# A change to a kernel

A Trainium2 kernel in Tile for eight cores. Each change is traced through the code before it is run; then its result is given, and at the end why.

## The inputs

From the reference program:

~~~python
D_MODEL = 1024
BATCH = 1
SEQ = 512
DEPTH = 2
N_MIXERS = 2
PLE_DIM = 256
ATT_HEADS = 16
ATT_HEAD_DIM = 64
ATT_WIDTH = ATT_HEADS * ATT_HEAD_DIM
QUERY_BLOCK = 128
REC_HEADS = 8
REC_KEY_DIM = 128
REC_VAL_DIM = 128
REC_WIDTH = REC_HEADS * REC_KEY_DIM
REC_VWIDTH = REC_HEADS * REC_VAL_DIM
CHUNK = 64
N_ATT_LAYERS = (DEPTH + 1) // 2
N_REC_LAYERS = DEPTH // 2
EPS = 1e-6
DEPTH_2 = 1
HEAD_DIM = 64
N_HEADS_A = 8
N_HEADS_B = 8
WIDTH_A = N_HEADS_A * HEAD_DIM
WIDTH_B = N_HEADS_B * HEAD_DIM
ROPE_DIM = HEAD_DIM // 4
ROPE_THETA = 500000.0
IDX_HEADS = 8
IDX_DIM = 64
TOPK_MAX = 256
BLOCK_Q = 128
D_FF = 4 * D_MODEL
IN_SPLITS = (WIDTH_A, WIDTH_A, WIDTH_A,
             WIDTH_B, WIDTH_B, WIDTH_B,
             IDX_HEADS * IDX_DIM, IDX_DIM,
             IDX_HEADS,
             D_MODEL, D_MODEL)
IN_COLS = sum(IN_SPLITS)
_drawn_inputs = setup_float32
def setup_float32(seed=0):
    out = dict(first_inputs(seed))
    for name, value in second_inputs(seed + 1).items():
        if name != "x":
            out[name + "_2"] = value
    return out
def setup_float32(seed=0):
    import zlib
    import numpy as np
    out = dict(_drawn_inputs(seed))
    spreads = {}
    factors = {'b_ada_2': 4.807, 'g_post_mix_2': 3.677, 'g_pre_ffn_2': 3.712, 'g_post_ffn_2': 3.82}
    for name, (base, spread) in spreads.items():
        noise = np.random.default_rng([zlib.crc32(name.encode()), seed]).standard_normal(out[name].shape)
        drawn = base * np.exp(spread * noise) if base else spread * noise
        out[name] = __import__('jax').numpy.asarray(drawn.astype(out[name].dtype))
    for name, factor in factors.items():
        out[name] = (out[name] * factor).astype(out[name].dtype)
    return out
def setup_inputs():
    return {k: jnp.asarray(v).astype(jnp.bfloat16) for k, v in setup_float32(0).items()}
~~~

## The kernel

This version passes the check below. Parts that the changes do not touch are left out, as marked.

~~~python
import math
import numpy as np
import ml_dtypes
import concourse.bass as bass
from concourse import mybir
BF = mybir.dt.bfloat16
F32 = mybir.dt.float32
H16 = mybir.dt.float16
ALU = mybir.AluOpType
ACT = mybir.ActivationFunctionType
AX = mybir.AxisListType
ALL = ("core_a", "core_b", "hbm")
# ... lines 13 to 24 left out
def host_consts():
# ... lines 26 to 32 left out
    blocks["strict01"] = (p < f) * 1.0
# ... lines 34 to 83 left out
class Coll:
    def __init__(self, tc, shared, sems):
        self.ctx = tc.collective(replica_groups=GROUPS, shared_outs=shared, sems=sems)
        self.cc = self.ctx.__enter__()
        self.i = 0
    def send(self, dst, src, repeat=None, rearrange=None, acquire=None):
        sem = self.cc.sems[self.i]
        self.i += 1
        kw = {"repeat": repeat} if repeat else {"rearrange": rearrange}
        inc = self.cc.remote_dma_broadcast_einops(dst, src, remote_sem=sem, **kw)
        return (sem, inc, [dst if acquire is None else acquire])
    def close(self, waits):
        for sem, inc, acq in waits:
            self.cc.wait_inc(sem, inc, acquire=acq)
        self.ctx.__exit__(None, None, None)
class Kern:
# ... lines 100 to 113 left out
    def bank(self, b, shape=(128, 512), dt=F32):
        return self.ps.tile(list(shape), dt, name=self.nm(f"b{b}"), tag=f"b{b}")
    def tmp(self, shape, dt, tag, bufs=None):
        return self.tp.tile(list(shape), dt, name=self.nm(tag), tag=tag, bufs=bufs)
    def act_t(self, shape, dt, name, tag=None):
        return self.ap.tile(list(shape), dt, name=self.nm(name), tag=tag or name)
# ... lines 120 to 155 left out
    def warm(self, n, bank=7):
        t = self.bank(bank)
        for _ in range(n):
            self.nc.tensor.matmul(t[:], lhsT=self.C["ident"], rhs=self.t16[:, 0:512], start=True, stop=True)
    def rstd_of(self, cols, bank, extra=None):
# ... lines 161 to 188 left out
    def norm_T_dg(self, u16, r, banks, name):
        nc = self.nc
        dg = self.tmp([128, 128], H16, "dg")
        nc.vector.tensor_scalar(dg[:], self.C["ident"], r[:], None, ALU.mult)
        uT = self.act_t([128, 8, 64], H16, name, tag="uT")
        for h in range(2):
            pt = self.bank(banks[h], (128, 4, 64))
            for j in range(4):
                nc.tensor.matmul(pt[:, j], lhsT=u16[:, j * 128:(j + 1) * 128], rhs=dg[:, h * 64:(h + 1) * 64], start=True, stop=True)
            if h == 0:
                nc.vector.tensor_copy(uT[:, 0:4, :], pt[:])
            else:
                e = nc.scalar.copy(uT[:, 4:8, :], pt[:])
        return uT, e
    def start(self):
# ... lines 204 to 215 left out
        nc.scalar.preload_act_table_set("natural_log_exp_and_others")
        for a in range(1, 4):
            self.ld(self.xf[:, a], xv[:, a])
        self.C = {k: self.t16[:, o:o + w] for k, (o, w) in off.items()}
# ... lines 220 to 239 left out
    def norm0(self):
# ... lines 241 to 254 left out
        def dg_mm(a):
            dg = self.tmp([128, 128], H16, "dg")
            nc.vector.tensor_scalar(dg[:], self.C["ident"], r[:, a:a + 1], None, ALU.mult)
# ... lines 258 to 262 left out
        def rst(a):
            c = slice(a, a + 1)
# ... lines 265 to 291 left out
    def softmax_front(self, S, n, last=None):
        nc = self.nc
        nm = self.tmp([128, 1], F32, "nmax", bufs=4)
        nc.vector.tensor_reduce(nm[:], S[:, 0:n], AX.X, ALU.max, negate=True)
        P = self.tmp([128, 512], H16, "P", bufs=3)
        den = self.tmp([128, 1], F32, "den", bufs=4)
        nc.scalar.activation(P[:, 0:n], S[:, 0:n], ACT.Exp, bias=nm[:], accum_out=den[:])
        return P, den
    def softmax_mid(self, P, den, nb, bank):
        nc = self.nc
        rden = self.tmp([128, 1], F32, "rden", bufs=4)
        nc.vector.reciprocal(rden[:], den[:])
        dg = self.tmp([128, 128], H16, "dg")
        nc.vector.tensor_scalar(dg[:], self.C["ident"], rden[:], None, ALU.mult)
        pt = self.bank(bank, (128, 4, 128))
        for kb in range(nb):
            nc.tensor.matmul(pt[:, kb, :], lhsT=P[:, kb * 128:(kb + 1) * 128], rhs=dg[:], start=True, stop=True)
        return pt
    def softmax_evac(self, pt, nb, on_act=True):
        PT = self.tmp([128, 4, 128], H16, "PT", bufs=3)
        if on_act:
            self.nc.scalar.copy(PT[:, 0:nb, :], pt[:, 0:nb, :])
        else:
            self.nc.vector.tensor_copy(PT[:, 0:nb, :], pt[:, 0:nb, :])
        return PT
    def plain_T(self, src16, bank, name, tag):
        nc = self.nc
        pt = self.bank(bank, (128, 4, 2, 64), H16)
        for j in range(4):
            nc.tensor.transpose(pt[:, j], src16[:, j * 128:(j + 1) * 128], self.C["ident"])
        hT = self.act_t([128, 8, 64], H16, name, tag=tag)
        nc.vector.tensor_copy(hT[:, 0:4, :], pt[:, :, 0, :])
        nc.scalar.copy(hT[:, 4:8, :], pt[:, :, 1, :])
# ... lines 325 to 331 left out
    def ple_pre(self, pn, w, b1, b2):
# ... lines 333 to 335 left out
        pt = self.bank(b1, (128, 2, 64), H16)
        for k in range(2):
            nc.tensor.transpose(pt[:, k, :], ph[:, k * 128:(k + 1) * 128], self.C["ident"][0:64, 0:64])
        pT = self.tmp([128, 2, 64], H16, "pT", bufs=1)
        nc.vector.tensor_copy(pT[:], pt[:])
        ps = self.bank(b2)
        self.pairs(ps, lambda k: pT[:, k, :], lambda k, h: w[:, k, h * 512:(h + 1) * 512], range(2))
        pp = self.act_t([128, 512], F32, "pp")
        nc.scalar.mul(pp[:], ps[:], 0.5)
        return pp
    def post(self, yT, wo, wg, gpost, pp, h, hTp, gpre, name, mid=None, mid2=None):
# ... lines 347 to 350 left out
        py = self.bank(1)
# ... lines 352 to 358 left out
        for e in range(2):
            sl = slice(e * 256, e * 256 + 256)
            nc.vector.tensor_tensor(t16[:, sl], py[:, sl], gpost[:, sl], ALU.mult)
            pt = self.bank(2 + e, (128, 2, 2, 64), H16)
            for j in range(2):
                nc.tensor.transpose(pt[:, j], t16[:, (2 * e + j) * 128:(2 * e + j + 1) * 128], self.C["ident"])
            pts.append(pt)
# ... lines 366 to 369 left out
        nc.scalar.copy(hT[:, :, 2:4, :], pts[1][:].rearrange("p j h t -> p h j t"))
# ... lines 371 to 376 left out
        nc.scalar.copy(hg[:], ph[:])
# ... lines 378 to 389 left out
        S = [slice(0, 256), slice(256, 512)]
        for e in range(2):
            self.stt(pre[:, S[e]], pg[:, S[e]], r[:], hg[:, S[e]], ALU.mult, ALU.add)
            nc.scalar.activation(th[:, S[e]], pre[:, S[e]], ACT.Tanh, scale=0.5)
        for e in range(2):
            self.stt(t2[:, S[e]], th[:, S[e]], 1.0, pp[:, S[e]], ALU.add, ALU.mult)
        for e in range(2):
            nc.vector.tensor_tensor(h2[:, S[e]], h1[:, S[e]], t2[:, S[e]], ALU.add)
            s = self.tmp([128, 1], F32, "ss2", bufs=4)
            self.sumsq(h2[:, S[e]], s[:])
            sss.append(s[:])
        for e in range(2):
            if gpre is not None:
                nc.vector.tensor_tensor(u16[:, S[e]], h2[:, S[e]], gpre[:, S[e]], ALU.mult)
            else:
                nc.vector.tensor_copy(u16[:, S[e]], h2[:, S[e]])
# ... lines 406 to 409 left out
    def fox(self, U):
        nc, C = self.nc, self.C
        w = self.w0
        pf, pq, pk, pv, pg = self.bank(0), self.bank(1), self.bank(2), self.bank(4, (128, 4, 128)), self.bank(3)
        self.proj_T(U, lambda k: self.w0f[:, k, :], pf, 2)
        self.proj_T(U, lambda k: w[:, 0, k, :], pq)
# ... lines 416 to 420 left out
        nc.scalar.activation(a[:], a[:], ACT.Exp, scale=-1.0)
        nc.scalar.activation(a[:], a[:], ACT.Ln, bias=1.0)
        qz = self.qz
        nc.scalar.mul(qz[0][0:64, :], pq[0:64, :], 0.125)
        cs = self.tmp([2, 512], F32, "g2", bufs=1)
        nc.vector.tensor_tensor_scan(cs[:], m[:], a[:], 0.0, ALU.add, ALU.subtract)
        nc.scalar.mul(qz[1][64:128, :], pq[64:128, :], 0.125)
        kT = self.act_t([128, 512], H16, "kT")
        nc.scalar.copy(kT[:], pk[:])
# ... lines 430 to 432 left out
        nc.scalar.preload_act_table_set("exp_and_others")
        units = [(i, hd) for i in (3, 2, 1, 0) for hd in range(2)]
        Sb = [5, 6, 1, 2]
        Ss, fr, pt, PT = {}, {}, {}, {}
        def emit_S(t):
            i, hd = units[t]
            n = (i + 1) * 128
            S = Ss[t] = self.bank(Sb[t % 4])
            nc.tensor.matmul(S[:, 0:n], lhsT=qz[hd][:, i * 128:n], rhs=kT[:, 0:n], start=True, stop=False)
            nc.tensor.matmul(S[:, i * 128:n], lhsT=C["ident"], rhs=C["diagneg"], start=False, stop=False)
            nc.tensor.matmul(S[:, 0:n], lhsT=C["negsel"][:, hd * 128:(hd + 1) * 128], rhs=caug[:, 0:n], start=False, stop=True)
# ... lines 444 to 446 left out
        vN = self.act_t([128, 4, 128], H16, "vN")
        gs = self.act_t([128, 512], F32, "gs")
        po = [None, None]
        for t in range(11):
            if t < 8:
                fr[t] = self.softmax_front(Ss[t], (units[t][0] + 1) * 128)
            if 0 <= t - 1 < 8:
                pt[t - 1] = self.softmax_mid(*fr[t - 1], units[t - 1][0] + 1, (7, 0)[t % 2])
            if t == 2:
                nc.vector.tensor_copy(vN[:], pv[:])
            if 3 <= t + 3 < 8 and t + 3 > 2:
                emit_S(t + 3)
            if 0 <= t - 2 < 8:
                PT[t - 2] = self.softmax_evac(pt[t - 2], units[t - 2][0] + 1, on_act=(t % 2 == 1))
            if t < 4:
                self.proj_T(U, lambda k: w[:, 3, k, :], pg, ks=[2 * t, 2 * t + 1])
            if t == 4:
                th = self.tmp([128, 512], F32, "th", bufs=2)
                nc.scalar.activation(th[:], pg[:], ACT.Tanh, scale=0.5)
                self.stt(gs[:], th[:], 1.0, pg[:], ALU.add, ALU.mult)
            if t >= 3:
# ... lines 468 to 474 left out
                for kb in range(i + 1):
                    nc.tensor.matmul(po[i // 2][b:b + 64, o:o + 128], lhsT=vN[:, kb, b:b + 64], rhs=PT[t - 3][:, kb, :], start=(kb == 0), stop=(kb == i))
        return po, gs
    def hgrn(self, U):
        nc, C = self.nc, self.C
        w = self.w1
        pf, pq, pg, pi = self.bank(0), self.bank(1), self.bank(2), self.bank(3, (128, 4, 128))
        lo, hi = range(4), range(4, 8)
        wj = lambda j: (lambda k: w[:, j, k, :])
        self.proj_T(U, wj(1), pf, ks=lo)
        self.proj_T(U, wj(0), pq, ks=lo)
        self.proj_T(U, wj(1), pf, ks=hi)
        self.proj_T(U, wj(0), pq, ks=hi)
        self.proj_N(U, wj(2), pi)
        self.proj_T(U, wj(3), pg)
        H = [slice(0, 256), slice(256, 512)]
# ... lines 491 to 505 left out
        A, V = nc.scalar, nc.vector
        for e in range(2):
            A.activation(ef[:, H[e]], pf[:, H[e]], ACT.Exp, scale=-1.0)
            V.tensor_scalar(ef[:, H[e]], ef[:, H[e]], E40, None, ALU.min)
        for e in range(2):
            A.activation(l1[:, H[e]], ef[:, H[e]], ACT.Ln, scale=self.lb1[:], bias=1.0)
            A.activation(l2[:, H[e]], ef[:, H[e]], ACT.Ln, bias=1.0)
        dr = self.tmp([128, 7], F32, "dr", bufs=1)
        D = self.tmp([128, 7], F32, "D", bufs=1)
        for e in range(2):
            V.tensor_tensor_scan(Bf[:, H[e]], l1[:, H[e]], l2[:, H[e]], 0.0 if e == 0 else Bf[:, 255:256], ALU.add, ALU.subtract)
            a = slice(4 * e, 4 * e + 4)
            V.tensor_tensor(d[:, a], B[:, a], B[:, a, 31:32].broadcast_to([128, 4, 64]), ALU.subtract)
            A.activation(sg[:, H[e]], l2[:, H[e]], ACT.Exp, scale=-1.0)
            nc.gpsimd.tensor_scalar(kk[:, H[e]], sg[:, H[e]], self.nlb[:], self.plb[:], ALU.mult, ALU.add)
        for e in range(2):
            A.activation(em[:, H[e]], df[:, H[e]], ACT.Exp, scale=-1.0)
            A.activation(ep[:, H[e]], df[:, H[e]], ACT.Exp)
        V.tensor_tensor(dr[:], B[:, 1:8, 31], B[:, 0:7, 31], ALU.subtract)
        A.activation(D[:], dr[:], ACT.Exp)
        A.copy(iN[:], pi[:])
        eg = self.tmp([128, 512], F32, "g0", bufs=1)
        A.activation(eg[:], pg[:], ACT.Exp, scale=-1.0)
# ... lines 529 to 536 left out
        def kd_t(e):
            self.stt(kd[:, H[e]], em[:, H[e]], E80, kk[:, H[e]], ALU.min, ALU.mult)
# ... lines 539 to 541 left out
        def qd_s(e):
            self.stt(qd[:, H[e]], ep[:, H[e]], E80, pq[:, H[e]], ALU.min, ALU.mult)
# ... lines 544 to 551 left out
        def state(c):
            z = pz[c % 2][:, c // 2, :]
            t = self.tmp([128, 128], F32, "T")
            if c == 0:
                V.tensor_copy(t[:], z)
# ... lines 557 to 562 left out
        V.tensor_copy(kN[:, 0:2, :], pts[0][:])
        zz(range(4))
        kd_t(1)
        A.copy(kN[:, 2:4, :], pts[1][:])
# ... lines 567 to 569 left out
        V.tensor_scalar(eg[:], eg[:], E40, None, ALU.min)
        def mask(e, q):
            b = q * 64
            V.tensor_tensor(sT[b:b + 64, 2 * e:2 * e + 2, q, :], psc[e][b:b + 64, :, q, :], C["causT"][b:b + 64].unsqueeze(1).broadcast_to([64, 2, 64]), ALU.mult)
# ... lines 574 to 579 left out
        for c in range(7):
# ... lines 581 to 584 left out
            if c == 3:
                A.activation(eg[:], eg[:], ACT.Exp, scale=-1.0)
# ... lines 587 to 590 left out
            if c == 5:
                A.activation(o2[:, H[0]], pos[0][:].rearrange("p a b -> p (a b)"), ACT.Square)
            if c == 6:
                pm[0] = self.bank(5, (128, 256))
                nc.tensor.matmul(pm[0][:], lhsT=C["ones128"], rhs=o2[:, H[0]], start=True, stop=True)
# ... lines 596 to 602 left out
        V.tensor_tensor(og[:, H[0]], gs[:, H[0]], pos[0][:].rearrange("p a b -> p (a b)"), ALU.mult)
        A.activation(o2[:, H[1]], pos[1][:].rearrange("p a b -> p (a b)"), ACT.Square)
        pm[1] = self.bank(6, (128, 256))
        nc.tensor.matmul(pm[1][:], lhsT=C["ones128"], rhs=o2[:, H[1]], start=True, stop=True)
        self.warm(7, 2)
        A.activation(rs[0][:], rs[0][:], ACT.Exp, scale=-0.5)
        V.tensor_tensor(og[:, H[1]], gs[:, H[1]], pos[1][:].rearrange("p a b -> p (a b)"), ALU.mult)
        A.activation(rs[1][:], pm[1][:], ACT.Ln, bias=self.eps[:])
        A.activation(rs[1][:], rs[1][:], ACT.Exp, scale=-0.5)
        for e in range(2):
            last = V.tensor_tensor(y[:, H[e]], rs[e][:], og[:, H[e]], ALU.mult)
# ... lines 614 to 629 left out
    def ada_act(self):
        nc = self.nc
        th = self.const([128, 8], F32, "cth")
        nc.scalar.activation(th[:], self.cT[:], ACT.Tanh, scale=0.5)
# ... lines 634 to 640 left out
        nc.scalar.activation(tl[:], dl[:], ACT.Tanh, scale=0.5)
# ... lines 642 to 671 left out
    def ada_bc(self, banks):
        nc, pss = self.nc, []
        self.gbc = []
        for v, b in zip(self.gav, banks):
            ps = self.bank(b)
            for k in range(8):
                h, jj = k // 4, k % 4
                nc.tensor.matmul(ps[h * 64:(h + 1) * 64, jj * 128:(jj + 1) * 128], lhsT=v[:, k:k + 1].broadcast_to([128, 64]), rhs=self.C["ident"], start=True, stop=True)
# ... lines 680 to 686 left out
    def norm_mod_T(self, u16, r, G, sh, banks, name, pos=range(8)):
        nc = self.nc
        dg = self.tmp([128, 128], H16, "dg")
        nc.vector.tensor_scalar(dg[:], self.C["ident"], r[:], None, ALU.mult)
# ... lines 691 to 695 left out
        for k in (0, 1, 4, 5):
            nc.vector.tensor_scalar(uT[:, pos[k], :], pts[0][:, k % 4, k // 4, :], G[:, k:k + 1], sh[:, k:k + 1], ALU.mult, ALU.add)
        for k in (2, 3, 6, 7):
            e = nc.scalar.activation(uT[:, pos[k], :], pts[1][:, k % 4 - 2, k // 4, :], ACT.Identity, bias=sh[:, k:k + 1], scale=G[:, k:k + 1])
        return uT, e
    def rope(self, eng, src, out, n, m, tag):
        rn = self.rope_n[0:n]
        sh = [n, m, 8]
        cosb = rn[:, 0:8].unsqueeze(1).broadcast_to(sh)
        sinb = rn[:, 8:16].unsqueeze(1).broadcast_to(sh)
        x1, x2 = src[:, :, 0:8], src[:, :, 8:16]
        tt = [self.tmp(sh, F32, f"{tag}{j}", bufs=1) for j in range(4)]
        eng.tensor_tensor(tt[0][:], x1, cosb, ALU.mult)
        eng.tensor_tensor(tt[1][:], x2, sinb, ALU.mult)
        eng.tensor_tensor(tt[2][:], x2, cosb, ALU.mult)
        eng.tensor_tensor(tt[3][:], x1, sinb, ALU.mult)
        eng.tensor_tensor(out[:, :, 0:8], tt[0][:], tt[1][:], ALU.subtract)
        eng.tensor_tensor(out[:, :, 8:16], tt[2][:], tt[3][:], ALU.add)
    def indexer(self, uT, c, wqk):
        nc, C = self.nc, self.C
        A, V, P = nc.scalar, nc.vector, nc.tensor
        w = self.w2i
        pk, pw = self.bank(1, (64, 64)), self.bank(3, (128, 4))
        pq = [self.bank(2, (64, 4, 64)), self.bank(5, (64, 4, 64))]
        KO = (0, 1, 4, 5, 2, 3, 6, 7)
        for n, k in enumerate(KO):
            P.matmul(pk[:], lhsT=uT[:, k, :], rhs=w[:, k, 512:576], start=(n == 0), stop=(n == 7))
        def pqm(e, ks):
            for k in ks:
                P.matmul(pq[e][:].rearrange("p h d -> p (h d)"), lhsT=uT[:, k, :], rhs=w[:, k, e * 256:e * 256 + 256], start=(k == 0), stop=(k == 7))
        pqm(0, range(8))
        pqm(1, range(4))
        kq = self.act_t([64, 1, 64], H16, "kq")
        kf = self.tmp([64, 1, 16], F32, "kf", bufs=1)
        V.tensor_copy(kf[:, 0, :], pk[:, 0:16])
        V.tensor_copy(kq[:, 0, :], pk[:])
        self.rope(V, kf, kq, 64, 1, "ka")
        ptk = self.bank(0, (64, 64), H16)
        P.transpose(ptk[:], kq[:, 0, :], C["ident"][0:64, 0:64])
        pqm(1, range(4, 8))
        wv = w[:, :, 576:584].rearrange("p k (m e) -> p k e m", e=2)
        for e in range(2):
            for k in range(8):
                P.matmul(pw[e * 64:(e + 1) * 64, :], lhsT=uT[:, k, :], rhs=wv[:, k, e, :], start=(k == 0), stop=(k == 7))
        qk = self.act_t([64, 8, 64], H16, "qk")
        kTo = self.act_t([64, 64], H16, "kTo")
        qfs = [self.tmp([64, 4, 16], F32, f"qf{e}", bufs=1) for e in range(2)]
# ... lines 743 to 763 stand in the diff
        for m in range(4):
            V.tensor_scalar(wd[:, m], C["j64"].unsqueeze(1).broadcast_to([128, 2, 64]), wi[:, m:m + 1], None, ALU.mult)
        self.ada_bc_out(1)
        akq = self.act_t([128, 8, 64], H16, "akq", tag="kT")
        qfA = self.tmp([128, 8, 16], F32, "qfA", bufs=1)
        A.copy(akq[:], pA[:].rearrange("p (h d) -> p h d", h=8))
        A.copy(qfA[:], pA[:].rearrange("p (h d) -> p h d", h=8)[:, :, 0:16])
        self.rope(nc.gpsimd, qfA, akq, 128, 8, "rA")
        return qkT, wd, wk, ev, akq
    def scores(self, qkT, wd, bproj, at):
        nc = self.nc
        R = self.act_t([128, 4, 512], H16, "relR")
        kiT = self.kiT
        for m in range(4):
            ps = self.bank((0, 7, 2, 3)[m])
            nc.tensor.matmul(ps[:], lhsT=qkT[:, 2 * m:2 * m + 2, :], rhs=kiT[:].rearrange("p r f -> p (r f)"), start=True, stop=True)
            if m % 2:
                nc.scalar.activation(R[:, m, :], ps[:], ACT.Relu)
            else:
                nc.vector.tensor_scalar(R[:, m, :], ps[:], 0.0, None, ALU.max)
        bproj(range(4))
        raw, pis = self.bank(1), self.bank(4)
        for o in (raw, pis):
            for m in range(4):
                nc.tensor.matmul(o[:], lhsT=wd[:, m].rearrange("p a b -> p (a b)"), rhs=R[:, m, :], start=(m == 0), stop=(m == 3 and o is raw))
        nc.tensor.matmul(pis[:], lhsT=self.identb[:], rhs=self.caus[:], start=False, stop=True)
        bproj(range(4, 8))
        at()
        isc = self.act_t([128, 512], F32, "isc", tag="gs")
        nc.scalar.copy(isc[:], pis[:])
        mx = self.tmp([128, 1], F32, "mx", bufs=1)
        mn = self.tmp([128, 1], F32, "mn", bufs=1)
        nc.vector.tensor_reduce(mx[:], raw[:], AX.X, ALU.max)
        nc.vector.tensor_reduce(mn[:], raw[:], AX.X, ALU.min)
        rng = self.tmp([128, 1], F32, "rng", bufs=1)
        nc.vector.tensor_tensor(rng[:], mx[:], mn[:], ALU.subtract)
        tab = self.tmp([128, 5 * ROUNDS], F32, "tktab2", bufs=1)
        nc.vector.tensor_scalar(tab[:], self.tk[:, 4:4 + 5 * ROUNDS], rng[:], None, ALU.mult)
        return isc, mn, tab
    def select(self, isc, lo, tab, bg, bank):
        nc = self.nc
        V = nc.vector
        sgn, tgt = self.tk[:, 0:2], self.tk[:, 2:4]
        j1 = self.tmp([128, 512], BF, "junk", bufs=1)
        j2 = self.tmp([128, 512], BF, "junk2", bufs=1)
        base = self.tmp([128, 2], F32, "tkbase", bufs=2)
        thr = self.tmp([128, 2], F32, "thr", bufs=2)
        self.stt(thr[:], sgn, lo[:], tab[:, 0:2], ALU.mult, ALU.add)
        pj = None
        for r in range(ROUNDS):
# ... lines 814 to 821 left out
            V.tensor_scalar(j1[:], isc[:], thr[:, 0:1], 0.0, ALU.is_ge, ALU.add, accum_out=cnt[:, 0:1])
            fl = self.tmp([128, 2], BF, "fl", bufs=2)
            V.tensor_tensor(fl[:], cnt[:], tgt, ALU.is_ge)
# ... lines 825 to 833 left out
        mask = self.act_t([64, 512], H16, "mask")
        V.tensor_scalar(mask[:], isc[0:64, :], nlo[0:64, :], NEG, ALU.is_lt, ALU.mult)
        return mask
    def build(self):
# ... lines 838 to 840 left out
        C = self.C
        G = nc.gpsimd
# ... lines 843 to 849 left out
        self.kiT = self.const([64, 8, 64], H16, "kiT")
# ... lines 851 to 866 left out
        G.memset(self.eps[:], 1e-6)
        for t in self.qz:
            G.memset(t[:], 0.0)
        G.memset(self.caug[:], 0.0)
        yT = self.act_t([128, 8, 64], H16, "yT", tag="yTa")
        c = Coll(tc, [yT[:]], 1)
        G.memset(self.sT[:], 0.0)
        G.memset(self.modmine[:], 0.0)
        x16 = self.tmp([128, 512], H16, "u16", bufs=1)
        nc.gpsimd.tensor_copy(x16[:], self.xs[:])
        nc.gpsimd.tensor_copy(self.identb[:], C["ident"])
        po, gs = self.fox(U0)
        y = self.act_t([128, 512], H16, "y", tag="y")
        for e in (1, 0):
            ev = self.stt(y[:, e * 256:(e + 1) * 256], po[e][:], 0.5, gs[:, e * 256:(e + 1) * 256], ALU.mult, ALU.mult)
        c.close([c.send(yT[:], y[:].rearrange("p (s f) -> p s f", s=8), rearrange="R p S f -> S p R f")])
        self.warm(2)
        hT0 = self.plain_T(x16, 1, "hT0", "hT0")
        self.warm(3)
        pp0 = self.ple_pre(pn0, wpr0, 5, 0)
        self.gate(ev)
        self.w1 = wp.tile([128, 4, 8, 128], BF, name="w1", tag="w1")
        wr = ins["rec_w_in"][0].rearrange("(k p) c -> p k c", p=128)
        gpre1 = self.bc_rows(ins["norm_pre"][1], "gpre", tag="gpre")
        for j in (1, 0, 2, 3):
            self.ld(self.w1[:, j], wr[:, :, bass.ds(pid * 128 + j * 1024, 128)])
        wgA = wp.tile([128, 8, 1024], BF, name="wgA", tag="wC")
        w2 = ins["w_in_2"][0].rearrange("(k p) c -> p k c", p=128)
        for s in range(4):
            self.ld(wgA[:, 2 * s:2 * s + 2, :], w2[:, 2 * s:2 * s + 2, 3656:4680])
# ... lines 897 to 899 left out
        def mid0():
            self.modm = self.ada_mm(6)
            self.warm(2, 7)
        h, u16, r = self.post(yT, wo0, wg0, gpost0, pp0, self.xs, hT0, gpre1, "hS1", mid0, lambda: self.warm(2, 7))
        nc.scalar.preload_act_table_set("natural_log_exp_and_others")
        uT, ev = self.norm_T_dg(u16, r, (0, 6), "uT1")
        c.close([c.send(U1v[:, 0:4], uT[:, 0:4], repeat="R p k t -> S p k R t"), c.send(U1v[:, 4:8], uT[:, 4:8], repeat="R p k t -> S p k R t")])
        self.gate(ev)
        pn1, wpr1 = self.ple_load(1)
        gpost1 = self.bc_rows(ins["norm_post"][1], "gpost", tag="gpost")
        wg1 = self.load_full(ins["ple_w_gate"][1], "wg1", "wB")
        wo1 = self.load_full(ins["rec_w_out"][0], "wo1", "wA")
        h16 = self.tmp([128, 512], H16, "t16", bufs=1)
        nc.vector.tensor_copy(h16[:], h[:])
        mine = self.modmine
        nc.vector.tensor_tensor(mine[:, 0:6], self.modm[:], self.bT[:], ALU.add)
        hT1 = self.plain_T(h16, 4, "hT1", "hT0")
        self.warm(4)
        allm = self.const([128, 8, 8], F32, "modall")
        c = Coll(tc, [allm[:]], 1)
        c.close([c.send(allm[:], mine[:], repeat="R p f -> S p R f")])
        yT = self.act_t([128, 8, 64], H16, "yT", tag="yTb")
        c = Coll(tc, [yT[:]], 1)
        y, ev = self.hgrn(U1)
        c.close([c.send(yT[:], y[:].rearrange("p (s f) -> p s f", s=8), rearrange="R p S f -> S p R f")])
        pp1 = self.ple_pre(pn1, wpr1, 0, 3)
        self.gate(ev)
        nc.scalar.preload_act_table_set("exp_and_others")
        self.w2i = wp.tile([128, 8, 584], BF, name="w2i", tag="w0")
        for s in range(2):
            self.ld(self.w2i[:, 4 * s:4 * s + 4, :], w2[:, 4 * s:4 * s + 4, 3072:3656])
        self.rope_n = self.const([128, 16], F32, "ropen_t")
        self.caus = self.const([128, 512], BF, "caus_t")
        for e in range(2):
            self.ld(self.rope_n[e * 64:(e + 1) * 64, :], self.dram_tabs[0][bass.ds(pid * 64, 64), :])
            self.ld(self.caus[e * 64:(e + 1) * 64, :], self.dram_tabs[2][bass.ds(pid * 64, 64), :])
        self.tk = self.const([128, 4 + 5 * ROUNDS], F32, "tk")
        self.ld(self.tk[:], self.dram_tabs[3][:, :])
        wqk = wp.tile([128, 8, 1024], BF, name="w2qk", tag="wD")
        for s in range(4):
            self.ld(wqk[:, 2 * s:2 * s + 2, :], w2[:, 2 * s:2 * s + 2, 0:1024])
        w2h = self.w2h = self.act_t([128, 8, 4, 64], BF, "w2h", tag="U1")
        for n, o in enumerate((2048, 1536, 1024, 2560)):
            self.ld(w2h[:, :, n], w2[:, :, bass.ds(pid * 64 + o, 64)])
        self.ada_finish(allm)
        self.j01_t = self.const([128, 128], BF, "j01")
        nc.vector.tensor_scalar(self.j01_t[:], self.jf, 1024.0, None, ALU.mult)
        self.j01 = self.j01_t[:]
        U2, U2v = self.open_ag("U0")
# ... lines 949 to 955 stand in the diff
        w_a = c.send(U2v, uT[:], repeat="R p k t -> S p k R t")
        self.ada_bc_out(0)
        qkT, wd, wk, ev, akq = self.indexer(uT, c, wqk)
        c.close([w_a, wk])
        self.gate(ev)
        wgB = wp.tile([128, 8, 1024], BF, name="wgB", tag="wD")
        for s in range(4):
            self.ld(wgB[:, 2 * s:2 * s + 2, :], w2[:, 2 * s:2 * s + 2, 4680:5704])
        wup = wp.tile([128, 8, 1024], BF, name="wup", tag="wB")
        for b, nme in enumerate(("w_up_a_2", "w_up_b_2")):
            for s in range(2):
                self.ld(wup[b * 64:(b + 1) * 64, s * 4:s * 4 + 4, :], ins[nme][0].rearrange("(k p) c -> p k c", p=64)[:, s * 4:s * 4 + 4, :])
        wo2 = self.load_full(ins["w_out_2"][0], "wo2", "wA")
        kTall = wp.tile([64, 8, 512], H16, name="kTall", tag="wproj2")
        vall = wp.tile([128, 8, 4, 64], H16, name="vall", tag="wproj")
        ckv = Coll(tc, [kTall[:], vall[:]], 2)
        rounds = self.background(U2, uT, wgA, wgB, akq, ckv, kTall, vall)
        isc, lo, tab = self.scores(qkT, wd, self.s2["bproj"], self.s2["at"])
        mask = self.select(isc, lo, tab, lambda r: rounds[r](), 3)
        yTA = self.act_t([64, 8, 64], H16, "yTA")
        thA, thB = self.sel_attn(mask, vall, kTall, yTA)
        yTB = self.s2["yTB"]
        self.gate(self.y_ev)
        ff1 = wp.tile([128, 8, 512], BF, name="ff1", tag="w0")
        for s in range(4):
            self.ld(ff1[:, 2 * s:2 * s + 2, :], ins["w_ff1_2"][0].rearrange("(k p) c -> p k c", p=128)[:, 2 * s:2 * s + 2, :])
        ff2 = wp.tile([128, 4, 1024], BF, name="ff2", tag="w1")
        for s in range(4):
            self.ld(ff2[:, s:s + 1, :], ins["w_ff2_2"][0].rearrange("(k p) c -> p k c", p=128)[:, s:s + 1, :])
        U3, U3v = self.open_ag("U1")
        c = Coll(tc, [U3v], 2)
        u16, x2, r = self.post2(yTA, yTB, wup, wo2, h, thA, thB)
        self.warm(2)
        uT, ev = self.norm_mod_T(u16, r, self.G2, self.sh2, (0, 6), "uT3", (0, 1, 4, 5, 2, 3, 6, 7))
        c.close([c.send(U3v[:, 4 * e:4 * e + 4], uT[:, 4 * e:4 * e + 4], repeat="R p k t -> S p k R t") for e in range(2)])
        self.warm(7)
        recv = wp.tile([128, 2, 8, 256], BF, name="recv", tag="wD")
        c = Coll(tc, [recv[:, 0], recv[:, 1]], 2)
        self.ffn(U3, ff1, ff2, recv, c, x2)
    def background(self, U, uT, wgA, wgB, akq, ckv, kTall, vall):
        nc, C, W, tc = self.nc, self.C, self.w2h, self.tc
        st = self.s2 = {}
        A, V, P, G = nc.scalar, nc.vector, nc.tensor, nc.gpsimd
        kB, qB = self.qz[0][0:64], self.qz[1][0:64]
        kTA = self.act_t([64, 8, 64], H16, "qk")
        vN = self.act_t([128, 4, 128], H16, "vN")
        sps = [self.act_t([128, 512], H16, f"sp{kb}") for kb in range(4)]
        ez = [self.tmp([128, 512], F32, ("yn", "th", "yn", "th")[kb], bufs=2) for kb in range(4)]
        y = self.act_t([128, 512], H16, "y", tag="y")
        yTB = st["yTB"] = self.act_t([128, 8, 64], H16, "yTB", tag="yTa")
        nn = [512, 384, 256, 128]
        zb = [(0, 0), (7, 0), (2, 0), (7, 384)]
        def gate_mm(key, bank, w, a):
            if a == 0:
                st[key] = self.bank(bank)
            self.pairs(st[key], lambda k: uT[:, k, :], lambda k, hh: w[:, k, hh * 512:(hh + 1) * 512], range(2 * a, 2 * a + 2), first=(a == 0), last=(a == 3))
        def bproj(ks):
            if ks[0] == 0:
                st["pB"] = self.bank(5)
            for k in ks:
                P.matmul(st["pB"][:], lhsT=W[:, k, 0:2, :].rearrange("p a b -> p (a b)"), rhs=U[:, k, :], start=(k == 0), stop=(k == 7))
        def at():
            pt = st["pT"] = self.bank(6, (64, 8, 128), H16)
            for j in range(8):
                P.transpose(pt[:, j, :], akq[:, j, :], C["ident"])
        def v_half(e):
            if e == 0:
                st["pv"] = self.bank(4, (128, 4, 128))
            for j in (2 * e, 2 * e + 1):
                for k in range(8):
                    P.matmul(st["pv"][:, j, :], lhsT=U[:, k, j * 128:(j + 1) * 128], rhs=W[:, k, 2:4, :].rearrange("p a b -> p (a b)"), start=(k == 0), stop=(k == 7))
        def ex(kb):
            A.activation(ez[kb][:, 0:nn[kb]], st["z", kb], ACT.Exp)
            G.tensor_scalar(ez[kb][:, 0:nn[kb]], ez[kb][:, 0:nn[kb]], E40, None, ALU.min)
        def ln(kb):
# ... lines 1031 to 1037 stand in the diff
            P.matmul(out[:, 0:128], lhsT=C["ident"], rhs=C["diagnegT"], start=False, stop=False)
            P.matmul(out[:, 0:n], lhsT=C["trineg"], rhs=sps[kb][:, 0:n], start=False, stop=(kb == 3))
            for k2 in range(kb + 1, 4):
                P.matmul(out[:, (k2 - kb) * 128:n], lhsT=C["negones"], rhs=sps[k2][:, 0:nn[k2]], start=False, stop=(k2 == 3))
        def S(us):
            for u in us:
                s = st["S", u] = self.bank((1, 5, 2, 7)[u])
                for e in range(2):
                    P.matmul(s[e * 64:(e + 1) * 64, :], lhsT=st["qaT"][:, 2 * u + e, :], rhs=kTall[:, 2 * u + e, :], start=True, stop=False)
        def r0():
            A.copy(kB, st["pB"][0:64, :])
            A.mul(qB, st["pB"][64:128, :], 0.125)
            v_half(0)
            banks = {b: self.bank(b) for b in (0, 7, 2)}
            for kb in (3, 2, 1, 0):
                b, o = zb[kb]
                st["z", kb] = banks[b][:, o:o + nn[kb]]
                P.matmul(st["z", kb], lhsT=kB[:, kb * 128:(kb + 1) * 128], rhs=qB[:, kb * 128:512], start=True, stop=True)
        def r1():
            ex(3)
            ex(2)
            A.copy(kTA[:], st["pT"][:, :, 64:128])
            st["w1"] = ckv.send(kTall[:].rearrange("p h (r t) -> p h r t", r=8), kTA[:], repeat="R p h t -> S p h R t")
            v_half(1)
# ... lines 1062 to 1097 stand in the diff
        A, V, P = nc.scalar, nc.vector, nc.tensor
        vN, y, at23 = st["vN"], st["y"], st["at23"]
        fr, pt, PT = {}, {}, {}
# ... lines 1101 to 1157 stand in the diff
        nc = self.nc
        pa, pb = self.bank(0), self.bank(1)
        for p0, po, yy in ((0, pa, yTA), (64, pb, yTB)):
            for k in range(8):
                for hh in range(2):
                    nc.tensor.matmul(po[hh * 64:(hh + 1) * 64, :], lhsT=yy[p0:p0 + 64, k, :], rhs=wup[p0:p0 + 64, k, hh * 512:(hh + 1) * 512], start=(k == 0), stop=(k == 7))
        t1 = self.tmp([128, 512], F32, "pre", bufs=1)
        t2 = self.tmp([128, 512], F32, "t2", bufs=1)
        m16 = self.tmp([128, 512], H16, "t16", bufs=1)
        mT = self.act_t([128, 2, 4, 64], H16, "mT", tag="hT")
        self.stt(t1[:], thA[:], 1.0, pa[:], ALU.add, ALU.mult)
        for e in range(2):
            sl = slice(e * 256, e * 256 + 256)
            self.stt(t2[:, sl], thB[:, sl], 1.0, pb[:, sl], ALU.add, ALU.mult)
            nc.vector.tensor_tensor(m16[:, sl], t1[:, sl], t2[:, sl], ALU.add)
            pt = self.bank(2 + e, (128, 2, 2, 64), H16)
            for j in range(2):
                nc.tensor.transpose(pt[:, j], m16[:, (2 * e + j) * 128:(2 * e + j + 1) * 128], self.C["ident"])
            nc.scalar.mul(mT[:, :, 2 * e:2 * e + 2, :], pt[:].rearrange("p j h t -> p h j t"), 0.5)
        mTf = mT[:].rearrange("p h j t -> p (h j) t")
        py = self.bank(4)
        self.pairs(py, lambda k: mTf[:, k, :], lambda k, hh: wo2[:, k, hh * 512:(hh + 1) * 512], [0, 1, 4, 5, 2, 3, 6, 7])
        ss = self.tmp([128, 1], F32, "ss")
        self.sumsq(py[:], ss[:])
        t = self.tmp([128, 512], F32, "yn", bufs=2)
        nc.vector.tensor_tensor(t[:], py[:], self.gbc[0][:], ALU.mult)
        r = self.rstd_of([ss[:]], 5)
        x2 = self.act_t([128, 512], F32, "x2", tag="hS1")
        u16 = self.tmp([128, 512], H16, "u16", bufs=1)
        sss = []
        for e in range(2):
            sl = slice(e * 256, e * 256 + 256)
            self.stt(x2[:, sl], t[:, sl], r[:], h[:, sl], ALU.mult, ALU.add)
            s = self.tmp([128, 1], F32, "ss2", bufs=4)
            self.sumsq(x2[:, sl], s[:])
            nc.vector.tensor_copy(u16[:, sl], x2[:, sl])
            sss.append(s[:])
        return u16, x2, self.rstd_of(sss, 5)
    def ffn(self, U, ff1, ff2, recv, c, x2):
        nc = self.nc
        a2 = self.act_t([128, 4, 512], BF, "a2", tag="relR")
        phs = [self.bank(b) for b in (0, 1, 2, 3)]
        for m in range(4):
            for n, k in enumerate((0, 1, 4, 5)):
                nc.tensor.matmul(phs[m][:], lhsT=ff1[:, k, m * 128:(m + 1) * 128], rhs=U[:, n, :], start=(n == 0), stop=False)
        for m in range(4):
            for n, k in enumerate((2, 3, 6, 7)):
# ... lines 1205 to 1225 left out
        for n in range(8):
# ... lines 1227 to 1230 left out
            else:
                nc.scalar.copy(part[:, e, r8:r8 + 2, :], pfs[n][:])
            if n % 4 == 3:
                wts.append(c.send(recv[:, e], part[:, e], rearrange="R p S f -> S p R f"))
        c.close(wts)
# ... lines 1236 to 1239 left out
        for e in range(2):
            sl = slice(e * 256, e * 256 + 256)
            ps = self.bank(e, (128, 256))
            if e == 1:
                self.warm(6, 3)
# ... lines 1245 to 1253 left out
        for e in range(2):
            sl = slice(e * 256, e * 256 + 256)
            self.stt(o[:, e], t[:, sl], rr[:], x2[:, sl], ALU.mult, ALU.add)
            wts.append(c.send(oall[:, e], o[:, e], repeat="R p f -> S p R f"))
        c.close(wts)
# ... lines 1259 to 1262 left out
~~~

## The check

Each version is built for the chip and then run in the instruction-level simulator with its race detector on. The run must end, and the outputs must be finite and agree with the reference within bounds. A version can fail by a data race, a semaphore race, a deadlock, NaN or inf, wrong values, a read of memory that it has not written, or a refusal by the build. The simulator fills memory that was never written with NaN and refuses most reads of bytes that still belong to an earlier tile. Tile gives a tile its slot at its first write; tiles of one tag take their slots in the order in which the code first writes them, while other ready work may be reordered; a deadlock over slots is found when the kernel is built.

## Change 1, to the kernel above

~~~diff
--- before.py
+++ after.py
@@ -743,21 +743,24 @@
         pA = self.bank(6)
         def pam(ks):
             self.pairs(pA, lambda k: uT[:, k, :], lambda k, hh: wqk[:, k, hh * 512:(hh + 1) * 512], ks, first=(ks[0] == 0), last=(ks[-1] == 7))
-        pam([0, 1, 2, 3])
         qkT = self.act_t([64, 8, 64], H16, "qkT")
-        for e in range(2):
-            hs = slice(4 * e, 4 * e + 4)
-            V.tensor_copy(qfs[e][:], pq[e][:, :, 0:16])
-            A.copy(qk[:, hs], pq[e][:])
-            if e == 0:
-                ev = A.copy(kTo[:], ptk[:])
-                wk = c.send(self.kiT[:], kTo[:], repeat="R p f -> S p R f")
-            self.rope(V, qfs[e], qk[:, hs], 64, 4, "rp")
+        H = [slice(0, 4), slice(4, 8)]
+        V.tensor_copy(qfs[0][:], pq[0][:, :, 0:16])
+        A.copy(qk[:, H[0]], pq[0][:])
+        ev = A.copy(kTo[:], ptk[:])
+        wk = c.send(self.kiT[:], kTo[:], repeat="R p f -> S p R f")
+        self.rope(V, qfs[0], qk[:, H[0]], 64, 4, "rp")
+        V.tensor_copy(qfs[1][:], pq[1][:, :, 0:16])
+        A.copy(qk[:, H[1]], pq[1][:])
+        pam([0, 1])
+        for e in range(2):
             pt = self.bank((1, 2)[e], (64, 4, 64), H16)
             for j in range(4):
                 P.transpose(pt[:, j, :], qk[:, 4 * e + j, :], C["ident"][0:64, 0:64])
-            A.copy(qkT[:, hs], pt[:])
-            pam([4 + 2 * e, 5 + 2 * e])
+            A.copy(qkT[:, H[e]], pt[:])
+            pam([2, 3] if e == 0 else [4, 5, 6, 7])
+            if e == 0:
+                self.rope(V, qfs[1], qk[:, H[1]], 64, 4, "rp")
         wi = self.tmp([128, 4], F32, "wi", bufs=1)
         V.tensor_copy(wi[:], pw[:])
         wd = self.act_t([128, 4, 2, 64], H16, "wd")
@@ -949,7 +952,7 @@
         c = Coll(tc, [U2v, self.kiT[:]], 2)
         def mid1():
             self.gps = self.ada_bc((3, 7))
-            self.warm(5, 2)
+            self.warm(9, 2)
         h, u16, r = self.post(yT, wo1, wg1, gpost1, pp1, h, hT1, None, "hS2", mid1, lambda: self.warm(4, 4))
         uT, ev = self.norm_mod_T(u16, r, self.G1, self.sh1, (0, 6), "uT2")
         nc.scalar.preload_act_table_set("natural_log_exp_and_others")
@@ -1031,7 +1034,7 @@
             A.activation(ez[kb][:, 0:nn[kb]], ez[kb][:, 0:nn[kb]], ACT.Ln, bias=1.0)
         def sp(kb):
             V.tensor_tensor(sps[kb][:, 0:nn[kb]], ez[kb][:, 0:nn[kb]], st["z", kb], ALU.max)
-            G.tensor_tensor(sps[kb][:, 0:128], sps[kb][:, 0:128], C["strict01"], ALU.mult)
+            (G if kb > 1 else V).tensor_tensor(sps[kb][:, 0:128], sps[kb][:, 0:128], C["strict01"], ALU.mult)
         def Aw(kb, out):
             n = nn[kb]
             P.matmul(out[:, 0:n], lhsT=kB[:, kb * 128:(kb + 1) * 128], rhs=qB[:, kb * 128:512], start=True, stop=False)
@@ -1062,36 +1065,46 @@
         def r2():
             ex(1)
             ex(0)
-            self.warm(3, 1)
+            gate_mm("gA", 1, wgA, 0)
         def r3():
             ln(3)
             ln(2)
             st["qaT"] = self.act_t([64, 8, 64], H16, "qkT")
             A.mul(st["qaT"][:], st["pT"][:, :, 0:64], 0.125)
-            self.warm(4, 1)
+            gate_mm("gA", 1, wgA, 1)
+            gate_mm("gA", 1, wgA, 2)
         def r4():
             sp(3)
             ln(1)
             ln(0)
             sp(2)
-            self.warm(4, 1)
+            gate_mm("gA", 1, wgA, 3)
+            S((1,))
+            self.warm(2, 6)
         def r5():
             A.copy(vN[:], st["pv"][:])
             w2 = ckv.send(vall[:], vN[:, :, 0:64], repeat="R p j f -> S p R j f")
             ckv.close([st["w1"], w2])
             st["cB"] = Coll(tc, [yTB[64:128]], 1)
             sp(1)
-            S((0, 1))
+            A.copy(thA[:], st["gA"][:])
+            S((2,))
             a23 = st["a23"] = self.bank(6)
             Aw(2, a23[:, 0:256])
             Aw(3, a23[:, 256:384])
+            S((0,))
+            self.warm(1, 4)
         def r6():
-            S((2, 3))
+            S((3,))
             st["at23"] = self.tmp([128, 512], H16, "att", bufs=3)
+            st["at1"] = self.tmp([128, 512], H16, "att", bufs=3)
             A.activation(st["at23"][:, 0:384], st["a23"][:, 0:384], ACT.Exp)
-            st["a1"] = self.bank(4)
-            Aw(1, st["a1"])
-        st.update(vN=vN, y=y, nn=nn, bproj=bproj, at=at, sp=sp, Aw=Aw, gA=lambda a: gate_mm("gApsum", 4, wgA, a), gB=lambda a: gate_mm("gBpsum", 6, wgB, a))
+            a1 = self.bank(4)
+            Aw(1, a1)
+            A.activation(st["at1"][:, 0:384], a1[:, 0:384], ACT.Exp)
+            self.warm(1, 6)
+        thA = self.act_t([128, 512], F32, "thA", tag="pp")
+        st.update(thA=thA, vN=vN, y=y, nn=nn, bproj=bproj, at=at, sp=sp, Aw=Aw, gB=lambda a: gate_mm("gBpsum", 6, wgB, a))
         return [r0, r1, r2, r3, r4, r5, r6]
     def sel_attn(self, mask, vall, kTall, yTA):
         nc, C, st = self.nc, self.C, self.s2
@@ -1101,57 +1114,51 @@
         for u in range(4):
             for e in range(2):
                 P.matmul(st["S", u][e * 64:(e + 1) * 64, :], lhsT=C["ident"][0:64, 0:64], rhs=mask[:], start=False, stop=True)
-        at1 = self.tmp([128, 512], H16, "att", bufs=3)
+        at1 = st["at1"]
         at0 = self.tmp([128, 512], H16, "att", bufs=3)
-        A.activation(at1[:, 0:384], st["a1"][:, 0:384], ACT.Exp)
         st["sp"](0)
-        fr[0] = self.softmax_front(st["S", 0], 512)
-        fr[1] = self.softmax_front(st["S", 1], 512)
+        for u in range(3):
+            fr[u] = self.softmax_front(st["S", u], 512)
         a0 = self.bank(0)
         st["Aw"](0, a0)
         sb = (1, 5, 2, 7)
         pt[0] = self.softmax_mid(*fr[0], 4, sb[0])
-        fr[2] = self.softmax_front(st["S", 2], 512)
+        fr[3] = self.softmax_front(st["S", 3], 512)
+        st["gB"](0)
+        pt[1] = self.softmax_mid(*fr[1], 4, sb[1])
         A.activation(at0[:], a0[:], ACT.Exp)
         PT[0] = self.softmax_evac(pt[0], 4, on_act=False)
-        pt[1] = self.softmax_mid(*fr[1], 4, sb[1])
-        st["gB"](0)
-        fr[3] = self.softmax_front(st["S", 3], 512)
         po = self.bank(3)
         poa = po[0:64, :].rearrange("p (h t) -> p h t", h=8)
         def pv(u):
             for e in range(2):
                 for kb in range(4):
                     P.matmul(poa[:, 2 * u + e, :], lhsT=vall[:, 2 * u + e, kb, :], rhs=PT[u][:, kb, e * 64:(e + 1) * 64], start=(kb == 0), stop=(kb == 3))
+        pt[2] = self.softmax_mid(*fr[2], 4, sb[2])
         P.matmul(po[64:128, :], lhsT=vN[:, 0, 64:128], rhs=at0[:], start=True, stop=False)
         P.matmul(po[64:128, 128:512], lhsT=vN[:, 1, 64:128], rhs=at1[:, 0:384], start=False, stop=False)
         P.matmul(po[64:128, 256:512], lhsT=vN[:, 2, 64:128], rhs=at23[:, 0:256], start=False, stop=False)
         P.matmul(po[64:128, 384:512], lhsT=vN[:, 3, 64:128], rhs=at23[:, 256:384], start=False, stop=True)
-        PT[1] = self.softmax_evac(pt[1], 4, on_act=False)
+        PT[1] = self.softmax_evac(pt[1], 4, on_act=True)
         A.copy(y[64:128, :], po[64:128, :])
         cB = st["cB"]
         cB.close([cB.send(self.s2["yTB"][64:128], y[64:128].rearrange("p (s f) -> p s f", s=8), rearrange="R p S f -> S p R f")])
-        pt[2] = self.softmax_mid(*fr[2], 4, sb[2])
+        pt[3] = self.softmax_mid(*fr[3], 4, sb[3])
+        PT[2] = self.softmax_evac(pt[2], 4, on_act=False)
         st["gB"](1)
-        pt[3] = self.softmax_mid(*fr[3], 4, sb[3])
-        st["gB"](2)
-        PT[2] = self.softmax_evac(pt[2], 4, on_act=True)
-        st["gB"](3)
         pv(0)
         pv(1)
-        st["gA"](0)
-        st["gA"](1)
         PT[3] = self.tmp([128, 4, 128], H16, "PT", bufs=3)
-        V.tensor_copy(PT[3][:], pt[3][:])
+        A.copy(PT[3][:], pt[3][:])
+        A.preload_act_table_set("exp_and_others")
         pv(2)
         pv(3)
-        A.preload_act_table_set("exp_and_others")
-        st["gA"](2)
-        st["gA"](3)
-        thA = self.act_t([128, 512], F32, "thA", tag="pp")
+        st["gB"](2)
+        st["gB"](3)
+        thA = st["thA"]
         thB = self.act_t([128, 512], F32, "thB", tag="hg")
         self.y_ev = V.tensor_copy(yTA[:], poa[:])
-        A.activation(thA[:], st["gApsum"][:], ACT.Tanh, scale=0.5)
+        A.activation(thA[:], thA[:], ACT.Tanh, scale=0.5)
         A.activation(thB[:], st["gBpsum"][:], ACT.Tanh, scale=0.5)
         return thA, thB
     def post2(self, yTA, yTB, wup, wo2, h, thA, thB):
~~~

### Trace

1. Inventory, hunk by hunk.
- `indexer`: `pam` is split as [0,1], [2,3], [4..7]. The half-1 copies move ahead of the loop and the half-1 rope sits after the e=0 transposes. Touches banks 0, 1, 2, 5, 6 and tags `rp0..3`.
- `mid1`: `self.warm(9, 2)` replaces 5 trips, bank 2.
- `sp`: the `strict01` product runs on VectorE for kb 0 and 1.
- `r2`..`r4`: the `gA` matmuls take the place of the warm-ups in bank 1. `S((1,))` moves from `r5` to `r4`.
- `r5`, `r6`: `thA` copied from `gA`; S(2), S(0), S(3) placed; `at1` and `a1` evacuated in `r6`.
- `sel_attn`: softmax order, gB order, evacuation engines and the `thA` tanh, now in place.

2. `indexer`, accumulation in pA. The k lists run 0,1 (first), 2,3, then 4..7 (`last=(ks[-1] == 7)`). Every k occurs once, the opening flag only on the first list, the closing flag only on the last. That is complete.

3. `indexer`, banks 1 and 2. Does `pt` at e=0 (bank 1) overrun `pk`? `V.tensor_copy(kq[:, 0, :], pk[:])` is pk's last read and is written earlier. At e=1, bank 2 held `pq[0]`, read by `V.tensor_copy(qfs[0]...)` and `A.copy(qk[:, H[0]], pq[0][:])`, both earlier. The e=1 transposes read `qk[:, 4 + j]` after `self.rope(V, qfs[1], qk[:, H[1]], ...)`, which is emitted at the end of trip e=0. So the rotated values are read. The `rp` temporaries have one slot each, but the first rope's last read of them precedes the second rope's first write, so no slot cycle arises.

4. `sp` on VectorE: SBUF operands of one shape and starting partition 0, the engine that just wrote `sps[kb]`. VectorE can do the product; RAW through `sps[kb]` is Tile's to order.

5. `gA` in bank 1. The earlier tenant is `raw`, read by the two reductions in `scores`, before any round. `gate_mm` a=0 creates the tile in `r2`, a=1 and 2 run in `r3`, a=3 in `r4`. k covers 0..7 in pairs. In `r5`, `A.copy(thA[:], st["gA"][:])` reads it, then `S((0,))` makes a new bank-1 tile. Name check: `thA` is assigned in `background` before `return`, so the closure finds it when `r5` runs. Tag `pp` held `pp1`, whose readers are in `post`, long before.

6. Warm-ups in other banks. `warm(2, 6)` in `r4`: bank 6 held `pT`, read by `kTA` in `r1` and `qaT` in `r3`. `warm(1, 4)` in `r5`: `pv` was read by `A.copy(vN...)` at the top of `r5`. `warm(1, 6)` in `r6`: `a23` was read by Exp before it. Each old tenant has its last reader earlier in the code.

7. S banks. S(1) takes bank 5, whose `pB` is read in `r0`. S(2) takes bank 2, where z2 is last read by `sp(2)` in `r4`. S(3) takes bank 7, holding z1 and z3; `sp(1)` in `r5` precedes `r6`. Bank 0 keeps z0 until `st["sp"](0)`, and `a0` follows it. PSUM slots hold.

8. S(1) operands. `P.matmul(s[...], lhsT=st["qaT"][:, 2 * u + e, :], rhs=kTall[:, 2 * u + e, :], start=True, stop=False)`. `qaT` is written in `r3`. Who writes `kTall` before the read? No local instruction does. It is filled by `st["w1"] = ckv.send(kTall[:]..., kTA[:], repeat="R p h t -> S p h R t")` in `r1`, a remote broadcast from the eight cores into each core's `kTall`. `send` only launches it and returns `(sem, inc, [dst])`.

9. Where is the arrival waited for? `ckv.close([st["w1"], w2])` calls `self.cc.wait_inc(sem, inc, acquire=acq)`, and that line is in `r5`. Formerly `S((0, 1))` came after it in `r5`. Now `r4` runs `S((1,))` one round earlier. Rounds are issued by index, `lambda r: rounds[r]()`, so `r4` is traced before the acquire. For Tile the acquire is then a later access to `kTall`, and gives S(1) no predecessor.

10. Could something else order it by accident? S(1) waits, among others, on `qaT` (ScalarE), on bank 5's old readers and on TensorE order behind `gA` a=3. The `gA` matmuls read `uT` and `wgA`, both local. The local `kTA` copy says only that this core may send its own 1/8 of the columns; the other seven cores' columns depend on their progress. The Trainium skill's DMA page makes the full completion semaphore the sign that data has landed; time elapsed since `r1` is no substitute. No wait on `w1` stands in front of S(1).

11. What shows first? S(1) reads `kTall[:, 2, :]` and `[:, 3, :]`, 512 columns each, 64 from each core. Those bytes are written by eight DMAs that nothing orders with the read. If a write has not landed, the read also meets unwritten bytes; that depends on the schedule. The unordered pair exists on every schedule.

12. Remaining S calls: S(2) and S(0) follow `ckv.close` in `r5`, and S(3) is in `r6`. Only u=1 is exposed.

13. `sel_attn`. `P` has 3 slots: fr[3] follows `softmax_mid(*fr[0])`, the reader of slot 0. `att` has 3 slots for `at23`, `at1`, `at0`. `PT[3]` needs PT[0]'s slot, read by `pv(0)` earlier. `pt[3]` is read by ScalarE, allowed for PSUM. gB 0..3 run in order in bank 6, after `warm(1, 6)`. `vall` is read after the close. No further fault here.

14. Weighing. The deciding fact is the S(1) read of `kTall` in `r4`, ahead of the only wait on its remote writes. A stale or unwritten read is the schedule-dependent form; the unordered access is certain. The forecast is a data race on `kTall`.

Verdict before the run: it fails with a data race (chance of passing: 6 in 100).

### Result

The version failed with a data race.

~~~text
concourse.bass_interp.WorkerRaceCondition: Worker process crashed during simulation: 4 (exit code 1), 5 (exit code 1), 7 (exit code 1)
Worker 4 raised bass_rust.RaceCondition: Multi-core race on kTall_1414: prior op issued by core 4, current op issued by core 3 (detected on core 3)
READ(kTall_1414) without proper synchronization with prior op WRITE(kTall_1414) that updates collective_7_88 to 2, but this READ only waited on collective_7_88 >= 0.
Prior Instruction I-1543 :  PL RemoteDMABroadcastHostgenTriggerAnt wait:S[monotonic_255]>=R[Pool_monotonic_255_cnt] out=[dt.float16@kTall_1414_set:[[4096, 64], [1, 4096]]] in=[dt.float16@qk_287_1418_set:[[512, 64], [1, 512]]] contiguous_bytes=128 remote_sem=108 remote_sem_name=collective_7_88 local_sem_update=SyncUpdate(sync_type='semaphore', id=122, ant_name='DMAHOSTGEN1_88', update_mode='sem-add-imm', update_value=16, update_reg=None) src_stride_d=0 src_stride_i=262144 src_stride_j=128 dst_stride_s=128 dst_stride_i=262144 dst_stride_j=1024 dim_i=64 dim_j=8 dst_shared=False cce=0 cce_dtype=0  [cut]
Current Instruction I-1634 :  PE Matmult wait:S[DMAHOSTGEN0_88]>=64 out=[dt.float32@b5_352_1633_set:[[512, 64], [1, 512]]] in=[dt.float16@kTall_1414_set+1024:[[4096, 64], [1, 512]], dt.float16@qkT_345_1599_set+128:[[512, 64], [1, 64]]] start_tensor_calc=True stop_tensor_calc=False tile_size=(64, 64) tile_position=(0, 0) ldweights=False  layer=timed_kernel
Prior Instruction Traceback:
File "kernel.py", line 83, in kernel
k.build()
File "kernel.py", line 977, in build
mask = self.select(isc, lo, tab, lambda r: rounds[r](), 3)
File "kernel.py", line 834, in select
bg(r)
File "kernel.py", line 977, in <lambda>
mask = self.select(isc, lo, tab, lambda r: rounds[r](), 3)
File "kernel.py", line 1063, in r1
st["w1"] = ckv.send
~~~

## Trying a fix

Step 9 found it. The message pairs core 4's `kTall` broadcast, adding 2 to `collective_7_88`, with core 3's Matmult into `b5`, which waited for 0. Offset `+1024` is head 2 times 512 columns: `S((1,))`, e=0. It belongs after `ckv.close`, where the old `S((0, 1))` stood.

~~~diff
--- before.py
+++ after.py
@@ -1080,5 +1080,4 @@
             sp(2)
             gate_mm("gA", 1, wgA, 3)
-            S((1,))
             self.warm(2, 6)
         def r5():
@@ -1088,4 +1087,5 @@
             st["cB"] = Coll(tc, [yTB[64:128]], 1)
             sp(1)
+            S((1,))
             A.copy(thA[:], st["gA"][:])
             S((2,))
~~~

All four S calls now follow the acquire of `kTall`, so each read waits for the full count. Bank 5 still passes from `pB` to S(1), and no tile is added. The TensorE order changes only by the move of S(1), which now follows `warm(2, 6)` and the `pj` matmuls of the next round. The warm-ups, the reordered softmax tiles and the early `thA` could hide a second fault, but their counts of slots and readers hold, which leaves a small risk. Chance of passing: 88 in 100.

The patched version passed the check.

The run confirms that `S((1,))` after `ckv.close` removes the race and that the rest of change 1 passes with it; the patched version was not run on a chip. This cures the fault. It gives up only the placement of S(1) in `r4`. By the same rule, a `wait_inc` for `st["w1"]` in `r4`, ahead of `S((1,))`, with only `w2` left to `ckv.close`, would also order the read.

## Why change 1 failed

By the meaning of `wait_inc`, the declaration binds this core's later accesses to the acquired buffer and not its earlier ones, so a remote push must be acquired before its reader in code order. Before the change, the close in `r5` stood ahead of every S call and protected them all.

On a chip harm is possible too: the Trainium skill's DMA page makes the full completion count the sign that data has landed, and this program held the matmul for none of it. A wrong result on a chip is not run.

The trace in hindsight. The forecast was right. Steps 8 to 10 decided it, and the message bears out the pair that they name. Step 11's doubt, whether the read would meet unwritten bytes, is not settled, since the detector stopped first. The trace named no second fault, and the patched version passed, which supports the conclusions of steps 2 to 7 and 12 to 13 in the simulator.

To carry over. When a consumer of a remotely pushed buffer is moved earlier, check that the `wait_inc` or `close` that acquires that buffer still precedes it in code order, because it holds only later accesses.
